# A change to a kernel

A Trainium2 kernel in raw Bass. Each change is traced through the code before it is run; then its result is given, and at the end why.

## The inputs

From the reference program:

~~~python
D_MODEL = 2048
BATCH = 1
SEQ = 256
DEPTH = 2
N_A_LAYERS = DEPTH // 2
N_B_LAYERS = DEPTH - N_A_LAYERS
S5_WIDTH = D_MODEL
S5_GROUP = 16
S5_GROUPS = S5_WIDTH // S5_GROUP
S5_STATE = 64
DT_MIN = 1e-3
DT_MAX = 1e-1
FOX_HEAD_DIM = 128
FOX_HEADS = D_MODEL // FOX_HEAD_DIM
FOX_WIDTH = FOX_HEADS * FOX_HEAD_DIM
Q_BLOCK = 128
RMS_EPS = 1e-6
NEG_INF = -1e30
F32 = jnp.float32
CHUNK = 64
EPS = 1e-6
NEG_INF_2 = -1e30
ROPE_BASE = 10000.0
RET_HEADS = 8
RET_DK = 128
RET_DV = 256
RET_QK_W = RET_HEADS * RET_DK
RET_V_W = RET_HEADS * RET_DV
MLA_HEADS = 16
MLA_Q_RANK = 512
MLA_KV_RANK = 512
MLA_NOPE = 128
MLA_ROPE = 64
MLA_DV = 128
MLA_V_W = MLA_HEADS * MLA_DV
N_BRANCH = 2
IN_SPLITS = (RET_QK_W, RET_QK_W, RET_V_W, RET_V_W, MLA_Q_RANK, MLA_KV_RANK, MLA_ROPE, MLA_V_W, N_BRANCH * D_MODEL)
D_IN = 2 * RET_QK_W + 2 * RET_V_W + MLA_Q_RANK + MLA_KV_RANK + MLA_ROPE + MLA_V_W + N_BRANCH * D_MODEL
_drawn_inputs = setup_inputs
def setup_inputs(seed=0):
    out = dict(first_inputs(seed))
    for name, value in second_inputs(seed + 1).items():
        if name != "x":
            out[name + "_2"] = value
    return out
def setup_inputs(seed=0):
    import zlib
    import numpy as np
    out = dict(_drawn_inputs(seed))
    spreads = {}
    factors = {'s5_a_re': 8.0,
     's5_b_glu': 8.0,
     'kv_norm': 3.648,
     'b_mod_2': 8.0,
     'g_norm_2': 8.0,
     'g_cq_2': 8.0,
     'g_ckv_2': 8.0,
     'w_uq_2': 5.787,
     'g_final_2': 2.82}
    for name, (base, spread) in spreads.items():
        noise = np.random.default_rng([zlib.crc32(name.encode()), seed]).standard_normal(out[name].shape)
        drawn = base * np.exp(spread * noise) if base else spread * noise
        out[name] = __import__('jax').numpy.asarray(drawn.astype(out[name].dtype))
    for name, factor in factors.items():
        out[name] = (out[name] * factor).astype(out[name].dtype)
    return out
~~~

## The kernel

This version passes the check below. Parts that the changes do not touch are left out, as marked.

~~~python
from contextlib import ExitStack
import math
import numpy as np
import concourse.bass as bass
from concourse import mybir
F32 = mybir.dt.float32
F32R = mybir.dt.float32r
I32 = mybir.dt.int32
ALU = mybir.AluOpType
ACT = mybir.ActivationFunctionType
AXX = mybir.AxisListType.X
P = 128
T = 256
# ... lines 14 to 21 left out
SG = 4
# ... lines 23 to 65 left out
TWO_PI_2 = float(np.float32(2 * math.pi - TWO_PI_1).view(np.uint32) & np.uint32(0xFFFFF000)) and \
    float((np.float32(2 * math.pi - TWO_PI_1).view(np.uint32) & np.uint32(0xFFFFF000)).view(np.float32))
TWO_PI_3 = float(np.float32(2 * math.pi - TWO_PI_1 - TWO_PI_2))
GELU_IN, GELU_CUBE = math.sqrt(2 / math.pi), 0.044715
NORMS = [("pre0", 1, D), ("post0", KT, D), ("mid", 4, D), ("post1", KT, D), ("pre_l0", 4, D), ("cq0", 1, 512), ("ckv0", 1, 512),
         ("pre_l1", KT, D), ("cq1", 1, 512), ("ckv1", 1, 512), ("final", KT, D)]
SPLITS = [("pre0", 4), ("gelu", 4), ("s5gated", 4), ("kv", 4), ("pre1", 4), ("foxgated", 4)] + \
# ... lines 73 to 82 left out
SPLIT_BEFORE = running(SPLITS)
STAGED_BEFORE = running([(n, g) for n, g in SPLITS if n[:-1] not in ("mlagated", "retgated") and n not in ("gelu", "foxgated")])
# ... lines 85 to 88 left out
def hybrid_program(nc, x_t, x_p, wstream, modstream, vecs, s5_adt, s5_b, s5_c, s5_cbd, fox_bf, positions,
                   eye, rope_inv, rope_swap, masks, decay, out):
    K = 1024
    BASE, TOP = 16512, 229344
    with ExitStack() as ctx:
# ... lines 94 to 108 left out
        xs = at("xs", [P, KT, 2, T], F32R, o_xs)
# ... lines 110 to 114 left out
        w1, w2, w3 = (at(f"w{i + 1}", [P, KT, T], F32, o_w[i]) for i in range(3))
# ... lines 116 to 118 left out
        ones_1 = at("ones_1", [P, 1], F32, take(32))
# ... lines 120 to 132 left out
        stat = at("stat", [P, 2, 8], F32, take(64))
# ... lines 134 to 136 left out
        s5braw = [at(f"s5braw{i}", [P, 2, PAIRS // SG, GC], F32, o_w[1] + i * 2 * K) for i in range(2)]
        cbd = at("cbd", [P, 2, PAIRS // SG, 2 * GC], F32, o_w[1] + 4 * K)
        bt = at("bt", [P, CH, 2, 4, P], F32, o_h)
        wgen = [at(f"wgen{i}", [P, 2, PAIRS // SG, 2, GC], F32, o) for i, o in
                enumerate((o_stg, o_stg + 4 * K, o_mod, o_mod + 4 * K))]
        k128 = at("k128", [P, CH, 4, P], F32, o_w[1] + 8 * K)
        wtmp = [at(f"wtmp{i}", [P, PAIRS // SG, GC], F32, o_mod + 8 * K + i * K) for i in range(2)]
        ptmp = [at(f"ptmp{i}", [P, PAIRS // SG, GC], F32, o_mod + 10 * K + i * K) for i in range(2)]
# ... lines 145 to 149 left out
        gtmp = [at(f"gtmp{i}", [P, 4, T], F32, o) for i, o in enumerate((o_mod + 8 * K, o_trig))]
# ... lines 151 to 167 left out
        bank = [ctx.enter_context(nc.psum_tensor(f"bank{i}", [P, 512], F32)) for i in range(6)]
# ... lines 169 to 171 left out
        def sem(name):
            if name not in sems:
                sems[name] = ctx.enter_context(nc.semaphore(name))
            return sems[name]
        raw_loaded = [sem(f"raw_loaded{i}") for i in range(RAW)]
        mod_loaded = [sem(f"mod_loaded{i}") for i in range(2)]
        (w_hi_done, w_lo_done, acc_done, acc_low_copied, acc_summed, mod_acc, mod_reduced, mod_added,
         x_staged, x_hi_done, x_lo_done, sq_done, sq_used, ms_ready, ms_rooted, rstd_ready, params_loaded,
         rope_swapped, rope_done) = map(sem, (
             "w_hi_done", "w_lo_done", "acc_done", "acc_low_copied", "acc_summed", "mod_acc", "mod_reduced",
             "mod_added", "x_staged", "x_hi_done", "x_lo_done", "sq_done", "sq_used", "ms_ready", "ms_rooted",
# ... lines 183 to 194 left out
        def group(buf):
            return lambda g: buf[:, 4 * g:4 * g + 4, :]
        def vcol(name):
            return lambda i: vec[:, VEC_AT[name] + i:VEC_AT[name] + i + 1]
        def stg_half(g):
            return stg[:, g % 2, :, :]
# ... lines 201 to 247 left out
        def group_pairs(g):
            return slice(PAIRS // SG * g, PAIRS // SG * (g + 1))
# ... lines 250 to 255 left out
        def twice(ap):
            return ap.rearrange("p k (a c) -> p k a c", a=1).to_broadcast([P, PAIRS // SG, 2, GC])
# ... lines 258 to 292 left out
        def _(pool):
            pool.memset(part[:, :], 1.0 / 256).then_inc(sem("ones_set"), 1)
            pool.memset(ones_1[:, :], 1.0).then_inc(sem("ones_set"), 1)
# ... lines 296 to 300 left out
            def later_power(g, d):
# ... lines 302 to 307 left out
                pool.tensor_tensor(out=w[:, 0, :, :, :], in0=twice(part_of(w, 0)), in1=twice(ptmp[0][:, :, :]), op=ALU.add)
                pool.tensor_tensor(out=w[:, 1, :, :, :], in0=twice(part_of(w, 1)), in1=twice(ptmp[1][:, :, :]), op=ALU.subtract
# ... lines 310 to 312 left out
            for g in range(SG):
# ... lines 314 to 316 left out
                if g + 2 < SG:
                    pool.dma_start(s5braw[g % 2][:, :, :, :], s5_b[:, :, group_pairs(g + 2), :]).then_inc(sem(f"b_again{g}"), 16)
                if g + 1 < SG:
                    pool.wait_ge(sem("k_done"), 4 * (g + 1))
                    pool.dma_start(cbd[:, :, :, :], s5_cbd[g + 1]).then_inc(sem("cbd_again"), 16)
            def half_lo(j):
# ... lines 323 to 325 left out
                pool.tensor_tensor(out=wlo[n % SPL][:, BW // 2:], in0=raw[n % RAW][:, BW // 2:],
                                   in1=whi[n % SPL][:, BW // 2:].bitcast(F32), op=ALU.subtract).then_inc(sem("w_lo_half"), 1)
            every = slice(0, PAIRS)
            def power_part(v, src, k, part):
# ... lines 330 to 335 left out
                elif part == 1:
                    link(pool.tensor_tensor(out=re, in0=re, in1=tmp, op=ALU.subtract))
# ... lines 338 to 340 left out
                else:
                    link(pool.tensor_tensor(out=im, in0=im, in1=tmp, op=ALU.add))
            for j in range(16):
                half_lo(j)
                if j == 0:
                    pool.wait_ge(sem("e_done"), 4 * SG)
                    pool.dma_start(craw[:, :, :, :], s5_c).then_inc(sem("c_loaded"), 16)
                    pool.wait_ge(sem("c_loaded"), 16)
                    pool.wait_ge(sem("k_done"), 4 * SG)
# ... lines 350 to 355 left out
            pool.wait_ge(sem("yi_done"), 8 * SG)
# ... lines 357 to 369 left out
        def _(act):
            link = linked(act, "act_step")
            def split_hi(n, s):
                slot = s % RAW
                act.wait_ge(raw_loaded[slot], n * 4 + (16 - 4 * slot))
                act.activation(whi[s % SPL][:, :], raw[slot][:, :], ACT.Copy).then_inc(w_hi_done, 1)
            def hi_piece(n, of, q):
# ... lines 377 to 379 left out
                ins = act.activation(whi[n % SPL][:, c], raw[n % RAW][:, c], ACT.Copy)
                ins.then_inc(w_hi_done if q == of - 1 else sem("w_hi_piece"), 1)
            def project(key, side=None):
                b0 = JOBS[key][0]
                def one(j, s):
                    piece, whole = pieces(key, j)
                    for t, par, _, q in tiles_of(key, j, s):
# ... lines 387 to 391 left out
                        act.activation(acctmp[:, par % 2, :], acc[par % 2][:, T:2 * T], ACT.Copy).then_inc(acc_low_copied, 1)
# ... lines 393 to 395 left out
            def square_tile(name, buf, ready, n0):
                def side(j):
# ... lines 398 to 400 left out
                    act.activation(stg_tiles[:, j % 8, :], buf[:, j, :], ACT.Square).then_inc(sq_done, 1)
                return side
            def squares(name, src, staging):
                for g in range(NSQUARES[name]):
                    if g >= 2:
                        act.wait_ge(sq_used, SQ_BEFORE[name] + g - 1)
                    act.activation(staging(g), src(g), ACT.Square).then_inc(sq_done, 1)
# ... lines 408 to 410 left out
            def split_x(name, src, dst, tiles):
                if tiles:
                    act.wait_ge(acc_done, tiles)
                for g in range(SPLIT_GROUPS[name]):
                    if name in STAGED_BEFORE:
                        act.wait_ge(x_staged, STAGED_BEFORE[name] + g + 1)
                    act.activation(dst[:, 4 * g:4 * g + 4, 0, :], src(g), ACT.Copy).then_inc(x_hi_done, 1)
# ... lines 418 to 421 left out
            def attend_slot(a0, k, heads):
                if k + 1 < heads:
                    i, a = k + 1, a0 + k + 1
                    act.wait_ge(sem("att_max"), a + 1)
                    for n, (lo, hi) in enumerate(((0, 128), (128, 384))):
                        last = act.activation(smx[:, i % 2, lo:hi], smx[:, i % 2, lo:hi], ACT.Exp,
                                              bias=stat[:, i % 2, 2 + n:3 + n], accum_out=stat[:, i % 2, 4 + n:5 + n])
                    last.then_inc(sem("att_exp"), 1)
                if 0 <= k - 1 < heads:
# ... lines 431 to 434 left out
                    act.activation(ptx[:, i % 2, :], bank[2][:, 0:384], ACT.Copy)
                    act.activation(vtx[:, i % 2, :], bank[3][:, 0:256], ACT.Copy).then_inc(sem("att_copied"), 1)
# ... lines 437 to 443 left out
            for g in range(4):
                act.wait_ge(x_loaded[g], 16)
                act.activation(group(w1)(g), group(h)(g), ACT.Square).then_inc(sem("pre0_square"), 1)
            root("pre0")
            split_hi(0, 0)
            split_x("pre0", stg_half, xs, 0)
            split_hi(1, 1)
            def take_e(g):
                act.wait_ge(sem("e_done"), 4 * (g + 1))
                for j in range(4):
                    act.activation(state[:, :, :, :].rearrange("p c r (q k j) -> p q j k r c", q=SG, j=4)[:, g, j, :, :, :],
                                   bank[j][:, :].rearrange("p (k r c) -> p k r c", k=4, r=2), ACT.Copy
                                   ).then_inc(sem("e_copied"), 1)
            def take_y(g):
                for b in range(2):
                    act.wait_ge(sem("y_done"), 2 * g + b + 1)
                    k = 4 * g + 2 * b
                    act.activation(w1[:, k:k + 2, :], bank[b][:, :].rearrange("p (a t) -> p a t", a=2), ACT.Copy
                                   ).then_inc(sem("y_copied"), 1)
            def take_b(g, i):
                d, r = divmod(i, 2)
                act.wait_ge(sem("b_turned"), 8 * g + i + 1)
                src = bank[4 + i % 2][:, :].rearrange("p (k n) -> p k n", k=4)
                for m in range(2):
                    last = act.activation(bt[:, d, r, :, 64 * m:64 * m + 64], src[:, :, 64 * m:64 * m + 64], ACT.Copy,
                                          scale=half_mask(m))
                last.then_inc(sem("bt_ready"), 1)
            def take_k(g):
                act.wait_ge(sem("k_done"), 4 * (g + 1))
                for j in range(4):
                    rows = slice(32 * j, 32 * j + 32)
                    src = bank[2][rows, :].rearrange("p (d k c) -> p d k c", d=CH, k=4)
                    for m in range(2):
                        last = act.activation(k128[rows, :, :, 32 * j + GC * m:32 * j + GC * m + GC],
                                              src[:, :, :, GC * m:GC * m + GC], ACT.Copy, scale=half_mask(m, rows))
                last.then_inc(sem("k_copied"), 1)
            act.wait_ge(params_loaded, 80)
            act.wait_ge(sem("k_zeroed"), 1)
            def u_side(j):
                g, i = divmod(j, 4)
                if i == 0 and g:
                    take_e(g - 1)
                if i == 1 and g:
                    take_y(g - 1)
                take_b(g, 2 * i)
                take_b(g, 2 * i + 1)
                if i == 3:
                    take_k(g)
            project((None, "u"), side=u_side)
            def z_side(j):
                if j == 0:
                    take_e(SG - 1)
                if j == 1:
                    take_y(SG - 1)
# ... lines 498 to 531 stand in the diff
                act.wait_ge(acc_summed, JOBS[(None, "glu")][1] + 4 * g + 4)
                for i in range(4 * g, 4 * g + 4):
                    last = act.activation(w3[:, i, :], w3[:, i, :], ACT.Sigmoid, bias=vcol("b_glu")(i))
                last.then_inc(sem("glu_gate"), 1)
            def glu_side(j):
                if j < 4:
                    if j >= 2:
                        act.wait_ge(sem("z_used"), j - 1)
                    act.activation(stg_half(j), group(w2)(j), ACT.Sigmoid).then_inc(sem("z_gate"), 1)
                elif j % 4 == 0:
                    glu_gate(j // 4 - 1)
            project((None, "glu"), side=glu_side)
            glu_gate(3)
            split_x("s5gated", group(w1), xs, JOBS[(None, "s5out")][1])
            project((None, "s5out"), side=square_tile("post0", w3, acc_summed, JOBS[(None, "s5out")][1]))
            root("post0")
            for g in range(4):
                if g >= 2:
                    act.wait_ge(sq_used, SQ_BEFORE["mid"] + g - 1)
                act.wait_ge(sem("residual"), g + 1)
                act.activation(stg_half(g), group(h)(g), ACT.Square).then_inc(sq_done, 1)
            root("mid")
            split_x("kv", stg_half, xs, JOBS[(None, "k")][1])
            project((None, "k"))
            act.wait_ge(x_lo_done, SPLIT_BEFORE["kv"] + 4)
            act.dma_start(posi[:, :], positions).then_inc(sem("positions_loaded"), 16)
            def trig_side(j):
                if j in (5, 7):
                    kind = (j - 5) // 2
                    act.wait_ge(sem("trig_arg"), kind + 1)
                    act.activation(trig[:, kind, 0, :], trig[:, kind, 0, :], ACT.Sin)
                    act.activation(trig[:, kind, 1, :], trig[:, kind, 1, :], ACT.Sin).then_inc(sem("trig_ready"), 1)
            project((None, "v"), side=trig_side)
            project((None, "f"))
            split_x("pre1", stg_half, xs, JOBS[(None, "q")][1])
            def forget(j):
                if j == 0:
                    act.wait_ge(sem("forget_in"), 1)
                    link(act.activation(fcum[0:FOX_H, 1, :], fcum[0:FOX_H, 0, :], ACT.Abs))
                    act.activation(fcum[0:FOX_H, 1, :], fcum[0:FOX_H, 1, :], ACT.Exp, scale=-1.0).then_inc(sem("forget_exp"), 1)
                if j == 1:
                    act.wait_ge(sem("forget_1p"), 1)
                    act.activation(fcum[0:FOX_H, 1, :], fcum[0:FOX_H, 1, :], ACT.Ln).then_inc(sem("forget_ln"), 1)
            project((None, "q"), side=forget)
            act.wait_ge(acc_summed, JOBS[(None, "foxz")][1])
            for g in range(4):
                act.activation(group(w3)(g), group(w3)(g), ACT.Copy, scale=FOX_SCALE).then_inc(sem("q_scaled"), 1)
            attend_slot(0, -1, FOX_H)
            def z_gate(g):
# ... lines 581 to 583 left out
                act.activation(zsig[:, :, :], group(w1)(g), ACT.Sigmoid).then_inc(sem("silu_gate"), 1)
# ... lines 585 to 592 left out
            for g in range(4):
                act.wait_ge(sem("silu_used"), g + 1)
                act.activation(xs[:, 4 * g:4 * g + 4, 0, :], group(w3)(g), ACT.Copy).then_inc(x_hi_done, 1)
            project((None, "foxout"), side=square_tile("post1", w1, acc_summed, JOBS[(None, "foxout")][1]))
            root("post1")
            for l in range(2):
                silu0, gates0 = 4 + 8 * l, 8 * l
                if l == 0:
                    for g in range(4):
# ... lines 602 to 604 left out
                        act.activation(stg_half(g), group(h)(g), ACT.Square).then_inc(sq_done, 1)
# ... lines 606 to 609 left out
                split_x(f"pre_l{l}", stg_half, xs, JOBS[(l, "rq")][1])
# ... lines 611 to 613 left out
                def ret_side(j):
                    if j % 2 == 0:
# ... lines 616 to 619 left out
                        act.activation(rvt[:, i % 2, :, :], bank[2 + i % 2][:, :].rearrange("p (a e) -> p a e", a=2), ACT.Copy
                                       ).then_inc(sem("ret_values"), 1)
                project((l, "ga"), side=ret_side)
                def norm_side(j):
                    g = j // 4
                    if j % 4 == 0:
                        act.wait_ge(sem("gn_centred"), 4 * l + g + 1)
                        act.activation(stg_half(0), group(w2)(g), ACT.Square).then_inc(sem("gn_squared"), 1)
# ... lines 628 to 630 left out
                    if j % 4 == 2:
                        act.activation(group(w3)(g), group(w3)(g), ACT.Sigmoid).then_inc(sem("ga_gate"), 1)
# ... lines 633 to 637 left out
                def silu_side(j):
# ... lines 639 to 643 left out
                    act.activation(stg_half(j), group(w1)(j), ACT.Sigmoid).then_inc(sem("silu_gate"), 1)
                project((l, "cq"), side=silu_side)
                def cq_side(j):
# ... lines 647 to 649 left out
                    if j == 1:
                        squares(f"cq{l}", lambda g: cqr[:, :, :], lambda g: stg_half(0))
                    if j == 2:
                        root(f"cq{l}")
                        act.wait_ge(sem("residual_away"), 16 * (l + 1))
                        split_x(f"cq{l}", lambda g: cqr[:, :, :], cqs, 0)
                project((l, "ckv"), side=cq_side)
                project((l, "kr"))
                def mg_side(j):
                    if j == 0:
                        squares(f"ckv{l}", lambda g: ckr[:, :, :], lambda g: stg_half(0))
                    if j == 1:
                        root(f"ckv{l}")
                        split_x(f"ckv{l}", lambda g: ckr[:, :, :], cks, 0)
                    if j % 4 == 3:
# ... lines 665 to 668 left out
                        act.activation(stg_half(g), group(w2)(g), ACT.Sigmoid).then_inc(sem("silu_gate"), 1)
# ... lines 670 to 678 left out
                for g in range(4):
                    act.wait_ge(sem("att_stored"), a0 + 4 * g + 4)
                    act.activation(xs[:, 4 * g:4 * g + 4, 0, :], group(w2)(g), ACT.Copy).then_inc(x_hi_done, 1)
                def back_side(j):
                    if j < 4:
                        act.activation(group(w3)(j), group(w3)(j), ACT.Sigmoid).then_inc(sem("gb_gate"), 1)
                    if j == 0:
                        act.wait_ge(sem("gated_away"), 16 * (l + 1))
                        act.wait_ge(x_lo_done, SPLIT_BEFORE[f"mlagated{l}"] + 4)
# ... lines 688 to 692 left out
                split_x(f"retgated{l}", group(w2), xs, JOBS[(l, "retproj")][1])
# ... lines 694 to 698 left out
                split_x(f"merged{l}", group(w1), xs, JOBS[(l, "out")][1])
# ... lines 700 to 703 left out
        def _(dve):
            link = linked(dve, "dve_step")
            def split_lo(n, s, shared=False):
# ... lines 707 to 710 left out
                dve.tensor_tensor(out=wlo[s % SPL][:, c], in0=raw[s % RAW][:, c], in1=whi[s % SPL][:, c].bitcast(F32),
                                  op=ALU.subtract).then_inc(w_lo_done, 1)
            hi_pieces = [0]
            def lo_piece(n, of, q):
# ... lines 715 to 720 left out
                ins = dve.tensor_tensor(out=wlo[n % SPL][:, c], in0=raw[n % RAW][:, c], in1=whi[n % SPL][:, c].bitcast(F32),
                                        op=ALU.subtract)
                if q == of - 1:
                    ins.then_inc(w_lo_done, 1)
            def project(key, dest, rows=P, side=None, turn=lambda ap: ap):
# ... lines 726 to 731 left out
                def one(j, s):
                    if mod is not None:
                        dve.wait_ge(mod_loaded[s % 2], j * 8 + (8 * (mod * MOD_STEPS - s % 2) + 16))
                        dve.wait_ge(mod_acc, j + (1 + (MOD_STEPS + 1) * mod))
                        dve.scalar_tensor_tensor(out=modacc[:, :], in0=modw[s % 2][:, :],
                                                 scalar=cact[:, bass.ds(j, 1)] if not isinstance(j, int) else cact[:, j:j + 1],
                                                 in1=modacc[:, :], op0=ALU.mult, op1=ALU.add).then_inc(mod_acc, 1)
                    piece, whole = pieces(key, j)
                    for t, par, jt, q in tiles_of(key, j, s):
# ... lines 741 to 743 left out
                        dve.tensor_tensor(out=dest(jt), in0=turn(acc[par % 2][0:rows, 0:T]), in1=turn(acctmp[0:rows, par % 2, :]),
                                          op=ALU.add).then_inc(acc_summed, 1)
# ... lines 746 to 748 left out
                if mod is not None:
# ... lines 750 to 752 left out
                    dve.tensor_tensor(out=modv[l][:, 8 * c:8 * c + 8], in0=bank[5][:, 0:8], in1=vec[:, b:b + 8],
                                      op=ALU.add).then_inc(mod_added, 1)
                    dve.wait_ge(mod_added, mod + 1)
            def rms(name):
                dve.wait_ge(sq_used, SQ_BEFORE[name] + NSQUARES[name])
                dve.tensor_scalar(rstd[:, :], bank[0][:, 0:T], 256 / OVER[name], EPS, ALU.mult, ALU.add
# ... lines 759 to 762 left out
            def split_x(name, src, dst, g):
                dve.wait_ge(x_hi_done, SPLIT_BEFORE[name] + g + 1)
                dve.tensor_tensor(out=dst[:, 4 * g:4 * g + 4, 1, :], in0=src(g), in1=dst[:, 4 * g:4 * g + 4, 0, :].bitcast(F32),
                                  op=ALU.subtract).then_inc(x_lo_done, 1)
            normed = [0]
            def norm_split(name, src, scale, shift=None, staged=stg_half, dst=xs, first=0, stage_only=False):
                n, g0 = SPLIT_GROUPS[name], SPLIT_BEFORE[name]
                for g in range(2 if stage_only else n + 1):
                    if first <= g < n:
                        if g >= 2:
                            dve.wait_ge(x_lo_done, g0 + g - 1)
                        for k in range(4):
                            ins = dve.scalar_tensor_tensor(out=staged(g)[:, k, :], in0=src[:, 4 * g + k, :], scalar=scale(4 * g + k),
# ... lines 776 to 779 left out
                        if shift is not None:
                            for k in range(4):
                                dve.wait_ge(sem("norm_scaled"), normed[0] - 3 + k)
                                ins = dve.tensor_scalar(staged(g)[:, k, :], staged(g)[:, k, :], shift(4 * g + k), None, ALU.add)
                        ins.then_inc(x_staged, 1)
                    if g >= 1 and not stage_only:
                        split_x(name, staged, dst, g - 1)
            def add_normed(src, scale, total):
                for g in range(5):
                    for i in range(4 * g, 4 * g + 4) if g < 4 else ():
                        dve.scalar_tensor_tensor(out=src[:, i, :], in0=src[:, i, :], scalar=scale(i), in1=rstd[:, :],
                                                 op0=ALU.mult, op1=ALU.mult).then_inc(sem("post_scaled"), 1)
                    if g:
                        dve.wait_ge(sem("post_scaled"), KT * total + 4 * g)
                        dve.tensor_tensor(out=group(h)(g - 1), in0=group(h)(g - 1), in1=group(src)(g - 1), op=ALU.add
                                          ).then_inc(sem("residual"), 1)
                dve.wait_ge(sem("residual"), 4 * total + 4)
            def reduce_angle(dst, src, k, quarter):
                link(dve.tensor_scalar(k, src, 1 / (2 * math.pi), 0.25 if quarter else 0.0, ALU.mult, ALU.add))
                link(dve.tensor_scalar(k, k, MAGIC, None, ALU.add))
                link(dve.tensor_scalar(k, k, MAGIC, None, ALU.subtract))
                link(dve.scalar_tensor_tensor(out=dst, in0=k, scalar=-TWO_PI_1, in1=src, op0=ALU.mult, op1=ALU.add))
                link(dve.scalar_tensor_tensor(out=dst, in0=k, scalar=-TWO_PI_2, in1=dst, op0=ALU.mult, op1=ALU.add))
                link(dve.scalar_tensor_tensor(out=dst, in0=k, scalar=-TWO_PI_3, in1=dst, op0=ALU.mult, op1=ALU.add))
                if quarter:
                    link(dve.tensor_scalar(dst, dst, math.pi / 2, None, ALU.add))
                return dve.tensor_scalar(dst, dst, PI, -PI, ALU.min, ALU.max)
            def tt(out_, a, b, op):
                return dve.tensor_tensor(out=out_, in0=a, in1=b, op=op)
            def rope(u, swapped, x, tmp, kind, n):
# ... lines 810 to 813 left out
                tt(x, x, tmp, ALU.add).then_inc(rope_done, 1)
            def attend_slot(a0, k, heads, scale, kind, finish):
                if k + 1 < heads:
# ... lines 817 to 820 left out
                    link(dve.scalar_tensor_tensor(out=smx[:, i % 2, :], in0=bank[i % 2][:, 0:384], scalar=scale,
                                                  in1=mask[:, kind, :], op0=ALU.mult, op1=ALU.add))
                    dve.reduce_max(stat[:, i % 2, 0:1], smx[:, i % 2, 0:128], AXX)
                    link(dve.reduce_max(stat[:, i % 2, 1:2], smx[:, i % 2, 128:384], AXX))
                    dve.tensor_scalar(stat[:, i % 2, 2:4], stat[:, i % 2, 0:2], -1.0, None, ALU.mult).then_inc(sem("att_max"), 1)
                if 0 <= k < heads:
                    i, a = k, a0 + k
                    dve.wait_ge(sem("att_exp"), a + 1)
                    link(dve.reciprocal(stat[:, i % 2, 6:8], stat[:, i % 2, 4:6]))
                    dve.tensor_scalar(smx[:, i % 2, 0:128], smx[:, i % 2, 0:128], stat[:, i % 2, 6:7], None, ALU.mult)
                    dve.tensor_scalar(smx[:, i % 2, 128:384], smx[:, i % 2, 128:384], stat[:, i % 2, 7:8], None, ALU.mult
# ... lines 832 to 850 left out
            link(dve.tensor_scalar(S[6], abr, 1.0, None, ALU.subtract))
            tt(S[7], ar, ar, ALU.mult)
            link(tt(S[8], ai, ai, ALU.mult))
            link(tt(S[7], S[7], S[8], ALU.add))
# ... lines 855 to 857 left out
            link(tt(S[8], S[8], S[9], ALU.add))
# ... lines 859 to 861 left out
            link(tt(S[9], S[9], S[10], ALU.subtract))
            link(tt(C[1], S[9], S[7], ALU.mult))
            half = lambda a: w1[:, 2 * a:2 * a + 2, :]
            for g in range(1, 4):
                dve.wait_ge(sem("pre0_square"), g + 1)
                link(tt(group(w1)(0), group(w1)(0), group(w1)(g), ALU.add))
            tt(half(0), half(0), half(1), ALU.add).then_inc(sq_done, 1)
# ... lines 869 to 879 left out
            def first_power(g):
# ... lines 881 to 886 left out
                else:
                    dve.wait_ge(x_lo_done, SPLIT_BEFORE["pre0"] + 4)
                complex_mul(wgen[0], b0, cr, b1, nci, nci, cr, ALU.add, ALU.subtract).then_inc(sem("s5_w0"), 1)
                dve.wait_ge(sem("s5_w0"), g + 1)
            def second_power(g):
                ps = group_pairs(g)
                ar_, ai_ = s5_const(2, ps), s5_const(3, ps)
                complex_mul(wgen[1], once(wgen[0], 1), ai_, once(wgen[0], 0), ar_, ar_, ai_, ALU.add, ALU.subtract
# ... lines 895 to 901 left out
            tt(C[4], C[4], S[0], ALU.subtract)
# ... lines 903 to 910 left out
            tt(C[6], C[6], S[1], ALU.subtract)
            tt(C[7], C[7], S[2], ALU.add)
            tt(C[8], C[8], S[3], ALU.subtract)
# ... lines 914 to 916 left out
            def skip(g):
                dve.wait_ge(sem("k_copied"), g + 1)
                for k in range(4):
                    last = dve.scalar_tensor_tensor(out=k128[:, 0, k, :], in0=ident[:, :], scalar=vcol("s5_d")(4 * g + k),
                                                    in1=k128[:, 0, k, :], op0=ALU.mult, op1=ALU.add)
                last.then_inc(sem("k_skip"), 1)
            def u_side(j):
                g, i = divmod(j, 4)
                if i == 0:
                    if g:
                        skip(g - 1)
                        second_power(g)
                if i == 3 and g + 1 < SG:
                    first_power(g + 1)
            project((None, "u"), lambda j: tile(w1, j), side=u_side)
            same, cross = s5c[:, 8:10, :], s5c[:, 10:12, :]
            hsame, hcross = s5c[:, 12:14, :], s5c[:, 14:16, :]
            scanned = sem("s5_scanned")
            def scan_step(c):
                prev, now, n0 = state[:, c - 1, :, :], state[:, c, :, :], 4 * (c - 1)
                if n0:
                    dve.wait_ge(scanned, n0)
                tt(hsame, same, prev, ALU.mult).then_inc(scanned, 1)
                tt(hcross, cross, prev[:, ::-1, :], ALU.mult).then_inc(scanned, 1)
                dve.wait_ge(scanned, n0 + 1)
                tt(hsame, hsame, now, ALU.add).then_inc(scanned, 1)
                dve.wait_ge(scanned, n0 + 3)
                tt(now, hsame, hcross, ALU.add).then_inc(scanned, 1)
            dve.wait_ge(sem("k_done"), 4 * SG)
            def z_side(j):
                if j == 7:
                    dve.wait_ge(sem("y_done"), 2 * SG)
                if j == 0:
                    skip(SG - 1)
                    dve.wait_ge(sem("e_copied"), 4 * SG)
                first = 1 + 63 * j // 16
                for c in range(first, 1 + 63 * (j + 1) // 16):
                    scan_step(c)
            project((None, "z"), lambda j: tile(w2, j), side=z_side)
            dve.wait_ge(sem("c_sigmoid"), 1)
            tt(cact[:, :], cact[:, :], vec[:, VEC_AT["c"]:VEC_AT["c"] + KT], ALU.mult).then_inc(sem("cact_ready"), 1)
            def y_add(g):
                dve.wait_ge(sem("yi_done"), 8 * (g + 1))
                for b in range(2):
                    k = 4 * g + 2 * b
                    y = later(w1[:, k:k + 2, :].rearrange("p a t -> p (a t)"))
                    for m in range(2):
                        part_ = later(ybank[g % 2][m][b][:, :])
                        last = dve.scalar_tensor_tensor(out=y, in0=part_, scalar=half_mask(m), in1=y, op0=ALU.mult, op1=ALU.add)
# ... lines 966 to 1000 stand in the diff
                tt(group(w1)(g), group(w1)(g), group(w3)(g), ALU.mult).then_inc(x_staged, 1)
            def glu_side(j):
# ... lines 1003 to 1010 stand in the diff
                    glu_mul(j // 4 - 1)
            project((None, "glu"), lambda j: tile(w3, j), side=glu_side)
            glu_mul(3)
            for g in range(4):
                dve.wait_ge(x_staged, STAGED_BEFORE["s5gated"] + g + 1)
                split_x("s5gated", group(w1), xs, g)
            project((None, "s5out"), lambda j: tile(w3, j).rearrange("p (c s) -> p s c", s=CH),
                    turn=lambda ap: ap.rearrange("p (s c) -> p s c", s=CH))
            rms("post0")
            dve.wait_ge(sem("x_back"), 16)
            add_normed(w3, vcol("norm_post0"), 0)
            rms("mid")
            norm_split("kv", h, vcol("kv_norm"))
            link(dve.memset(fcum[:, :, :], 0.0))
            link(dve.memset(fcum[0:FOX_H, 3, :], 1.0))
            project((None, "k"), lambda j: tile(w1, j))
            def trig_side(j):
                if j == 3:
                    dve.wait_ge(sem("positions_loaded"), 16)
                    link(dve.tensor_copy(angs[0][:, :], posi[:, :]))
                if j in (4, 6):
                    kind = (j - 4) // 2
                    link(dve.tensor_scalar(angs[1][:, :], angs[0][:, :], invf[:, kind:kind + 1], None, ALU.mult))
                    link(reduce_angle(trig[:, kind, 1, :], angs[1][:, :], angs[2][:, :], False))
                    reduce_angle(trig[:, kind, 0, :], angs[1][:, :], angs[2][:, :], True).then_inc(sem("trig_arg"), 1)
            project((None, "v"), lambda j: tile(w2, j), side=trig_side)
            norm_split("pre1", h, vcol("norm_pre1"), stage_only=True)
            project((None, "f"), lambda j: krope[0:FOX_H, :], rows=FOX_H)
            F = [fcum[0:FOX_H, i, :] for i in range(5)]
            def forget(j):
                if j == 0:
                    dve.tensor_scalar(F[0], krope[0:FOX_H, :], bfv[:, :], None, ALU.add).then_inc(sem("forget_in"), 1)
                    dve.wait_ge(sem("forget_exp"), 1)
                    dve.tensor_scalar(F[1], F[1], 1.0, None, ALU.add).then_inc(sem("forget_1p"), 1)
                if j == 1:
                    link(dve.tensor_scalar(F[0], F[0], 0.0, None, ALU.min))
                    dve.wait_ge(sem("forget_ln"), 1)
                    link(tt(F[0], F[0], F[1], ALU.subtract))
                    link(dve.tensor_tensor_scan(out=F[2], data0=F[3], data1=F[0], initial=0.0, op0=ALU.mult, op1=ALU.add))
                    dve.tensor_scalar(F[4], F[2], -1.0, None, ALU.mult).then_inc(sem("cum_ready"), 1)
            norm_split("pre1", h, vcol("norm_pre1"), first=2)
            project((None, "q"), lambda j: tile(w3, j), side=forget)
            dve.wait_ge(sem("masks_loaded"), 16)
            def silu_mul(base, g, z, gate, x):
                dve.wait_ge(sem("silu_gate"), base + g + 1)
                link(tt(gate, gate, z, ALU.mult))
                tt(x, x, gate, ALU.mult).then_inc(sem("silu_used"), 1)
            def fox_slot(k):
                attend_slot(0, k, FOX_H, 1.0, 0, lambda i, o: dve.tensor_copy(w3[:, i, :], o))
            def z_mul(g):
                dve.wait_ge(sem("att_stored"), 4 * g + 4)
                silu_mul(0, g, group(w1)(g), zsig[:, :, :], group(w3)(g))
# ... lines 1063 to 1071 left out
            for g in range(4):
                dve.wait_ge(sem("silu_used"), g + 1)
                split_x("foxgated", group(w3), xs, g)
# ... lines 1075 to 1077 left out
            for l in range(2):
                silu0 = 4 + 8 * l
                mv = modv[l]
                link(dve.tensor_scalar(gsc[:, :], mv[:, KT:2 * KT], 1.0, None, ALU.add))
# ... lines 1082 to 1114 left out
                def norm_side(j):
                    g = j // 4
                    n = 4 * l + g + 1
                    if j % 4 == 0:
                        dve.wait_ge(sem("gn_mean"), n)
                        mean = bank[0][:, :].rearrange("p (a b t) -> p a b t", a=2, b=1).to_broadcast([P, 2, 2, T])
                        tt(pair(group(w2)(g)), pair(group(w2)(g)), mean, ALU.subtract).then_inc(sem("gn_centred"), 1)
                    if j % 4 == 1:
                        dve.wait_ge(sem("gn_var"), n)
                        dve.tensor_scalar(vst, bank[1][:, :].rearrange("p (a t) -> p a t", a=2), EPS, None, ALU.add
                                          ).then_inc(sem("gn_eps"), 1)
                    if j % 4 == 2:
# ... lines 1127 to 1129 left out
                        tt(pair(group(w2)(g)), pair(group(w2)(g)), vb, ALU.mult).then_inc(sem("gn_normed"), 1)
                project((l, "rg"), lambda j: tile(w1, j), side=norm_side)
                dve.wait_ge(sem("gn_normed"), 4 * l + 4)
                project((l, "cq"), lambda j: tile(cqr, j),
                        side=lambda j: silu_mul(silu0, j, group(w1)(j), stg_half(j), group(w2)(j)))
# ... lines 1135 to 1139 left out
                def mg_side(j):
# ... lines 1141 to 1145 left out
                    if j % 4 == 3:
                        g = j // 4
                        dve.wait_ge(sem("silu_gate"), silu0 + 4 + g + 1)
                        tt(group(w2)(g), group(w2)(g), stg_half(g), ALU.mult).then_inc(sem("silu_used"), 1)
# ... lines 1150 to 1169 left out
                for g in range(4):
                    split_x(f"mlagated{l}", group(w2), xs, g)
                project((l, "mlaproj"), lambda j: tile(w1, j))
                dve.wait_ge(sem("gated_back"), 16 * (l + 1))
                for g in range(4):
                    split_x(f"retgated{l}", group(w2), xs, g)
                dve.wait_ge(acc_summed, JOBS[(l, "retproj")][1])
                def merge_side(j):
                    if j < 4:
                        dve.wait_ge(sem("gb_gate"), 4 * l + j + 1)
                        tt(group(w1)(j), group(w1)(j), group(w3)(j), ALU.mult).then_inc(sem("mla_weighed"), 1)
# ... lines 1181 to 1183 left out
                    if j >= 8:
# ... lines 1185 to 1188 left out
                        ins = tt(two(w1), two(w1), two(w3), ALU.add)
# ... lines 1190 to 1194 left out
                for g in range(4):
                    dve.wait_ge(sem("merged_half"), 4 * l + g + 1)
                    dve.wait_ge(x_staged, STAGED_BEFORE[f"merged{l}"] + g + 1)
                    split_x(f"merged{l}", group(w1), xs, g)
                dve.wait_ge(sem("residual_back"), 16 * (l + 1))
                def residual_side(j):
                    dve.wait_ge(acc_summed, JOBS[(l, "out")][1] + j + 1)
                    dve.scalar_tensor_tensor(out=h[:, j, :], in0=w2[:, j, :], scalar=mv[:, 2 * KT + j:2 * KT + j + 1],
                                             in1=h[:, j, :], op0=ALU.mult, op1=ALU.add).then_inc(sem("h_updated"), 1)
# ... lines 1204 to 1211 left out
        def _(pe):
            def project(key, x_split, fresh=None, cols=P, kts=KT, side=None, before_mod=None):
                b0 = JOBS[key][0]
                def one(j, s):
                    pe.wait_ge(w_lo_done, j + (b0 + 1))
                    w = (b0 + s) % SPL
                    for t, par, _, q in tiles_of(key, j, s):
                        if positive(j, t - 1):
                            pe.wait_ge(acc_summed, t - 1)
                        for k in range(kts):
                            if fresh and isinstance(j, int) and j == 0 and q == 0 and k % 4 == 0:
                                pe.wait_ge(x_lo_done, SPLIT_BEFORE[fresh] + k // 4 + 1)
# ... lines 1224 to 1230 left out
                if key in MOD_JOBS:
# ... lines 1232 to 1235 left out
                    for j in range(MODW // P):
                        for q in range(4):
                            rows = slice(32 * q, 32 * q + 32)
                            mm = pe.matmul(bank[5][rows, j:j + 1], modacc[:, j * P + 32 * q:j * P + 32 * q + 32], ones_1[:, :],
# ... lines 1240 to 1337 left out
                    if k % 2:
                        mm.then_inc(sem("y_done"), 1)
            def u_side(j):
                g, i = divmod(j, 4)
                if i == 0 and g:
                    ends(g - 1)
                if i == 1 and g:
                    within(g - 1)
                if j == 0:
                    pe.wait_ge(params_loaded, 80)
                turn_b(g, 2 * i)
                turn_b(g, 2 * i + 1)
                if i == 3:
                    kernels(g)
            project((None, "u"), xs, fresh="pre0", side=u_side)
            def z_side(j):
                if j == 0:
                    ends(SG - 1)
                if j == 1:
                    within(SG - 1)
            project((None, "z"), xs, side=z_side)
            def spread(s, r, p, m):
                if (r, p, m) == (0, 0, 1):
                    return vedge[64:P, s, 0, :]
                if (r, p, m) == (1, PAIRS - 1, 0):
                    return vedge[0:64, s, 1, :]
                at_p = (r * PAIRS + p - m) * GC
                return vgen[s][64 * m:64 * m + 64, :, :, :].rearrange("q r p c -> q (r p c)")[:, at_p:at_p + 2 * GC]
            def across(g):
                if g >= 2:
                    pe.wait_ge(sem("y_full"), g - 1)
                for k in range(4):
                    for s in range(CH):
                        at_k = (k % 2 * CH + s) * NCH
                        for r in range(2):
                            for j in range(4):
                                for m in range(2):
                                    rows = slice(64 * m, 64 * m + 64)
                                    p = 16 * g + 4 * k + j
                                    mm = pe.matmul(ybank[g % 2][m][k // 2][32 * j:32 * j + 32, at_k + 1:at_k + NCH],
                                                   spread(s, r, p, m), state[rows, 0:NCH - 1, r, p],
                                                   start=(r == 0), stop=(r == 1))
                                    if k == 3 and s == CH - 1 and r == 1:
                                        mm.then_inc(sem("yi_done"), 1)
            pe.wait_ge(acc_summed, 32)
            pe.wait_ge(sem("y_copied"), 2 * SG)
            pe.wait_ge(sem("v_ready"), 1)
            pe.wait_ge(sem("s5_scanned"), 4 * (NCH - 1))
            for g in range(SG):
                across(g)
            project((None, "glu"), xs, fresh="gelu")
            project((None, "s5out"), xs, fresh="s5gated", side=sum_side("post0"))
            sum_tile("post0", KT - 1)
            pe.wait_ge(ms_ready, NORM_NO["post0"] + 1)
            rms("mid", stg_half)
            project((None, "k"), xs, fresh="kv")
            project((None, "v"), xs)
            project((None, "f"), xs, cols=FOX_H)
            project((None, "q"), xs, fresh="pre1")
            pe.wait_ge(sem("q_scaled"), 4)
            pe.wait_ge(sem("cum_ready"), 1)
            def fox_scores(i, b):
                sel = ident[:, i:i + 1]
                for n, (lo, m) in enumerate(((0, P), (P, T))):
                    o = b[:, lo:lo + m]
                    pe.matmul(o, w3[:, i, n * P:(n + 1) * P], w1[:, i, 0:m], start=True, stop=False)
                    pe.matmul(o, fcum[:, 2, n * P:(n + 1) * P], sel.to_broadcast([P, m]), start=False, stop=False)
                    mm = pe.matmul(o, sel.to_broadcast([P, P]), fcum[:, 4, 0:m], start=False, stop=True)
                return mm
            pe.wait_ge(mod_added, 5)
            fox_slot = lambda k: attend_slot(0, k, FOX_H, fox_scores, lambda i: w2[:, i, :])
            fox_slot(-1)
            project((None, "foxz"), xs, side=fox_slot, before_mod=(sem("att_stored"), FOX_H - 2))
            fox_slot(FOX_H)
            pe.wait_ge(mod_added, 6)
            fox_slot(FOX_H + 1)
            project((None, "foxout"), xs, fresh="foxgated", side=sum_side("post1"))
            sum_tile("post1", KT - 1)
            for l in range(2):
                if l == 0:
                    pe.wait_ge(ms_ready, NORM_NO["pre_l0"])
                    rms("pre_l0", stg_half)
                project((l, "rq"), xs, fresh=f"pre_l{l}")
                project((l, "rk"), xs)
                def rope_side(j):
                    if j % 2:
                        u = j // 2
                        if u == 0:
                            pe.wait_ge(acc_summed, JOBS[(l, "rv")][1])
                        if u >= 4:
                            pe.wait_ge(rope_done, ROPE_L * l + u - 3)
                        rope(bank[u % 4][:, :], w1[:, 2 * u:2 * u + 2, :], 0)
                project((l, "rv"), xs, side=rope_side)
                def ret_score(i):
                    r = RET_H * l + i
                    if i >= 2:
                        pe.wait_ge(sem("ret_decayed"), r - 1)
                    q, k, b = w1[:, i, :], w1[:, RET_H + i, :], bank[i % 2]
                    pe.matmul(b[:, 0:T], k[:, 0:P], q, start=True, stop=True)
                    pe.matmul(b[:, T:384], k[:, P:T], q[:, P:T], start=True, stop=True).then_inc(sem("ret_scores"), 1)
# ... lines 1438 to 1469 left out
                def norm_side(j):
                    g = j // 4
                    if j % 4 == 0:
                        pe.wait_ge(sem("ret_stored"), RET_H * (l + 1))
                        src, b, done = group(w2)(g), bank[0], sem("gn_mean")
                    elif j % 4 == 1:
                        pe.wait_ge(sem("gn_squared"), 4 * l + g + 1)
                        src, b, done = stg_half(0), bank[1], sem("gn_var")
# ... lines 1478 to 1486 left out
                project((l, "ckv"), xs, side=lambda j: rms(f"cq{l}", lambda g: stg_half(0)) if j == 2 else None)
                project((l, "kr"), xs)
                def mg_side(j):
                    if j == 1:
                        rms(f"ckv{l}", lambda g: stg_half(0))
# ... lines 1492 to 1574 left out
def lay_out(x, norm_pre, norm_post, s5_w_in, s5_a_re, s5_a_im, s5_log_dt, s5_b_re, s5_b_im, s5_c_re, s5_c_im, s5_d,
# ... lines 1576 to 1598 left out
    a["s5_cbd"] = np.ascontiguousarray(cbd.reshape(P, 2, SG, PAIRS // SG, 2 * GC).transpose(2, 0, 1, 3, 4))
# ... lines 1600 to 1634 left out
~~~

## The check

Each version is built for the chip and then run in the instruction-level simulator with its race detector on. The run must end, and the outputs must be finite and agree with the reference within bounds. A version can fail by a data race, a semaphore race, a deadlock, NaN or inf, wrong values, a read of memory that it has not written, or a refusal by the build. The simulator fills memory that was never written with NaN and refuses most reads of bytes that still belong to an earlier tile. The race detector takes semaphore waits and drains, with what follows from them, as order. Queue order serves between TensorE's matmuls and transposes, except in the row-tile case below; on another engine it does not order a compute instruction's write after an earlier compute instruction's read, whatever the distance. It also counts as data races, when nothing orders them, two engines on one PSUM bank and 32-partition quadrant, reads included; two matmuls from different row tiles of one tiling mode into one bank and quadrant; and two Pool instructions in which different Q7 cores both read or both write the same 16 partitions, the cores being counted from each operand's start partition. A wait on an engine's compute instruction covers its earlier compute instructions. Most reads of SBUF or PSUM bytes last written under another tensor's name are refused, padding included.

## Change 1, to the kernel above

~~~diff
--- before.py
+++ after.py
@@ -498,34 +498,21 @@
                 if j == 8:
                     act.activation(cact[:, :], vec[:, VEC_AT["c"]:VEC_AT["c"] + KT], ACT.Sigmoid).then_inc(sem("c_sigmoid"), 1)
                 if j == 15:
-                    act.activation(stat[:, 0, 0:1], ones_1[:, :], ACT.Tanh)
+                    act.activation(stat[:, 0, 0:1], ones_1[:, :], ACT.Gelu_apprx_tanh)
             act.wait_ge(sem("ones_set"), 2)
             project((None, "z"), side=z_side)
-            def gelu_square(g):
+            def gelu(g):
                 act.wait_ge(sem("y_full"), g + 1)
-                if g >= 2:
-                    act.wait_ge(sem("gelu_done"), g - 1)
-                act.activation(gtmp[g % 2][:, :, :], group(w1)(g), ACT.Square, scale=math.sqrt(GELU_CUBE)
-                               ).then_inc(sem("gelu_squared"), 1)
-            def gelu_tanh(g):
-                act.wait_ge(sem("gelu_arg"), g + 1)
-                act.activation(gtmp[g % 2][:, :, :], gtmp[g % 2][:, :, :], ACT.Tanh, scale=GELU_IN).then_inc(sem("gelu_tanh"), 1)
+                act.activation(group(w1)(g), group(w1)(g), ACT.Gelu_apprx_tanh).then_inc(sem("gelu_done"), 1)
             def gelu_hi(g):
                 act.wait_ge(sem("gelu_done"), g + 1)
-                act.activation(xs[:, 4 * g:4 * g + 4, 0, :], group(w1)(g), ACT.Copy, scale=0.5).then_inc(x_hi_done, 1)
+                act.activation(xs[:, 4 * g:4 * g + 4, 0, :], group(w1)(g), ACT.Copy).then_inc(x_hi_done, 1)
             act.wait_ge(acc_done, 32)
-            gelu_square(0)
-            gelu_square(1)
-            gelu_tanh(0)
-            gelu_square(2)
-            gelu_tanh(1)
-            gelu_hi(0)
-            gelu_square(3)
-            gelu_tanh(2)
-            gelu_hi(1)
-            gelu_tanh(3)
-            gelu_hi(2)
-            gelu_hi(3)
+            gelu(0)
+            for g in range(1, SG):
+                gelu(g)
+                gelu_hi(g - 1)
+            gelu_hi(SG - 1)
             act.wait_ge(sem("yi_done"), 8 * SG)
             act.dma_start(mask[:, :, :], masks).then_inc(sem("masks_loaded"), 16)
             def glu_gate(g):
@@ -966,35 +953,12 @@
                         if m == 0:
                             link(last)
                 last.then_inc(sem("y_full"), 1)
-            def gelu_arg(g):
-                dve.wait_ge(sem("gelu_squared"), g + 1)
-                dve.scalar_tensor_tensor(out=gtmp[g % 2][:, :, :], in0=gtmp[g % 2][:, :, :], scalar=1.0, in1=group(w1)(g),
-                                         op0=ALU.add, op1=ALU.mult).then_inc(sem("gelu_arg"), 1)
-            def gelu_twice(g):
-                dve.wait_ge(sem("gelu_tanh"), g + 1)
-                dve.scalar_tensor_tensor(out=group(w1)(g), in0=gtmp[g % 2][:, :, :], scalar=1.0, in1=group(w1)(g),
-                                         op0=ALU.add, op1=ALU.mult).then_inc(sem("gelu_done"), 1)
-            def gelu_lo(g):
-                dve.wait_ge(x_hi_done, SPLIT_BEFORE["gelu"] + g + 1)
-                dve.scalar_tensor_tensor(out=xs[:, 4 * g:4 * g + 4, 1, :], in0=group(w1)(g), scalar=0.5,
-                                         in1=xs[:, 4 * g:4 * g + 4, 0, :].bitcast(F32), op0=ALU.mult, op1=ALU.subtract
-                                         ).then_inc(x_lo_done, 1)
             y_add(0)
             y_add(1)
-            gelu_arg(0)
-            y_add(2)
-            gelu_arg(1)
-            gelu_twice(0)
-            y_add(3)
-            gelu_arg(2)
-            gelu_twice(1)
-            gelu_lo(0)
-            gelu_arg(3)
-            gelu_twice(2)
-            gelu_lo(1)
-            gelu_twice(3)
-            gelu_lo(2)
-            gelu_lo(3)
+            for g in range(SG):
+                split_x("gelu", group(w1), xs, g)
+                if g + 2 < SG:
+                    y_add(g + 2)
             dve.wait_ge(sem("cact_ready"), 1)
             def glu_mul(g):
                 dve.wait_ge(sem("glu_gate"), g + 1)
@@ -1003,8 +967,7 @@
                 if j < 4:
                     dve.wait_ge(sem("z_gate"), j + 1)
                     link(tt(stg_half(j), stg_half(j), group(w2)(j), ALU.mult))
-                    dve.scalar_tensor_tensor(out=group(w1)(j), in0=group(w1)(j), scalar=0.5, in1=stg_half(j),
-                                             op0=ALU.mult, op1=ALU.mult).then_inc(sem("z_used"), 1)
+                    tt(group(w1)(j), group(w1)(j), stg_half(j), ALU.mult).then_inc(sem("z_used"), 1)
                 if j == 4:
                     dve.wait_ge(sem("z_used"), 4)
                 if j in (5, 9, 13):
~~~

### Trace

1. The hunks, in the diff's order.
 - ACT `z_side`, `j == 15`: the warming activation into `stat[:, 0, 0:1]` becomes `Gelu_apprx_tanh`.
 - ACT GELU: `gelu_square` and `gelu_tanh` go. `gelu(g)` works in place on `group(w1)(g)` and raises `gelu_done`. `gelu_hi` loses `scale=0.5`. The call order is new.
 - DVE GELU: `gelu_arg`, `gelu_twice` and `gelu_lo` go. `split_x("gelu", group(w1), xs, g)` alternates with `y_add(g + 2)`. The `gtmp` buffers and semaphores `gelu_squared`, `gelu_arg` and `gelu_tanh` have no printed user left.
 - DVE `glu_side`: the multiply into `group(w1)(j)` loses its 0.5.

2. The warming line. It reads `ones_1`, which Pool writes under `sem("ones_set")`, and writes one column of `stat`. The wait `act.wait_ge(sem("ones_set"), 2)` stands before `project((None, "z"), side=z_side)`, so it precedes the side call. Later softmax code rewrites `stat[..., 0:1]` with `reduce_max` before using it. Only the function name differs, with the same operands. Closed.

3. Is the function legal, and does it fit a table set? Operands are FP32 SBUF in and out, with immediate scale and bias. The Trainium skill's page on ScalarE lists a gelu_apprx_tanh set separate from the plain gelu one, and has the compiler insert the loads. A NEFF may use at most eight sets. The printed functions are Sigmoid, Exp, Ln, Sin, Square, Abs, Copy and the new one, plus whatever the unprinted `root` uses. Even one set for each expensive function gives about six. The Trainium skill does not say how the simulator evaluates this function; that remains a small uncertainty.

4. Algebra. Old: Square with scale sqrt(0.044715) gives 0.044715·y²; `gelu_arg` gives (that + 1)·y; Tanh with scale sqrt(2/π); `gelu_twice` gives (tanh + 1)·y, which is twice the tanh-form GELU. Three consumers halved it: `gelu_hi`, `gelu_lo` and `glu_side`. New: `w1` holds the tanh-form GELU itself. `gelu_hi` copies it unscaled, `split_x` computes `src(g)` minus hi, and `tt(group(w1)(j), group(w1)(j), stg_half(j), ALU.mult)` carries no half. Is any half left over? `glu_mul` is only `w1 * w3`, unchanged. All three halves went together, so the values agree.

5. Could the new alternation deadlock? DVE order: Y0, Y1, S0, Y2, S1, Y3, S2, S3. ACT order: G0, G1, H0, G2, H1, G3, H2, H3.
 - Y0 needs `yi_done` 8 and Y1 needs 16. PE's `across(0)` and `across(1)` wait on no `y_full`. Each `across` raises `yi_done` by 2·... with k=3, s=CH-1, r=1 over j=0..3 and m=0..1, which is 8. That matches.
 - G0 waits `y_full` 1, G1 waits 2, and both come from Y0 and Y1.
 - H0 waits `gelu_done` 1, from G0. S0 waits `x_hi_done` at `SPLIT_BEFORE["gelu"] + 1` = 5, from H0.
 - `across(2)` waits `y_full` 1 and `across(3)` waits 2, so `yi_done` reaches 32 without S0.
 - Y2 (24) gives `y_full` 3; G2 needs 3. H0 stands before G2, so S0 can pass before G2 needs Y2.
 - H1 gives 6; S1 passes; Y3 gives `y_full` 4; G3 passes. H1 stands before G3. H2, H3, S2 and S3 follow with 7 and 8.
 No cycle exists. `act.wait_ge(acc_done, 32)` before G0 needs only the u and z jobs, which PE finishes before `across`.

6. Races on `w1`. Y(g) ends with `last.then_inc(sem("y_full"), 1)`. Its b=0 final write has no link, but a wait on the later b=1 instruction covers earlier ones on DVE. G(g) therefore starts after all of Y(g)'s reads and writes, so its in-place write is ordered. G(g) followed by H(g)'s read is a read-after-write on ACT; `act.wait_ge(sem("gelu_done"), g + 1)` orders it. S(g) on DVE reads `w1` after `x_hi_done`, and that ACT increment covers G(g) as well. While Y2 runs, ACT may be in G1 or H1: groups 2 and 1 are disjoint tiles 8..11 and 4..7. Clean.

7. Races on `xs`. H(g) writes half 0 of the group after `acc_done` 32, so PE's u and z reads are finished. S(g) writes half 1 after `x_hi_done`, which follows that same wait on ACT, so PE's reads are covered there too. S reads half 0 written by H under the same wait. PE's `glu` with `fresh="gelu"` waits `x_lo_done` at 5, 6, 7, 8, all raised once by S0..S3 because `split_x` increments once. The counts in `SPLIT_BEFORE` are unchanged.

8. Does `glu_side` now write `w1` too early? ACT's reads of group j by H(j) are covered by DVE's wait in S(j). DVE's own reads in S(j) were formerly in `gelu_lo(j)`; a write on DVE after a read on DVE is not ordered by the queue. ACT's `z_gate` increment is awaited first, and the in-place `stg_half` multiply is linked: `link(tt(stg_half(j), ...))`. A wait on that later DVE instruction covers the earlier S(j), so the read is finished before the write to `group(w1)(j)`. The body of `linked` is not printed; its use after dependent steps shows a wait. Closed.

9. Semaphores. `gelu_done` moves from DVE increments to ACT increments, four either way, in queue order with one incrementing engine. Its printed waiters are only `gelu_hi`. The removed wait on `gelu_done` by `gelu_square` guarded `gtmp`, which no longer exists in use. A waiter of `gelu_squared`, `gelu_arg` or `gelu_tanh` in an omitted line cannot be excluded, but nothing printed waits on them.

10. Order lost through removed waits. ACT formerly learned of DVE up to `gelu_twice(3)`; now it learns up to Y3 through `y_full` 4. Between those, DVE touched only `gtmp`, `w1` and `xs`. The mask DMA still follows `act.wait_ge(sem("yi_done"), 8 * SG)`, and Y3's uses of `half_mask` and `ybank` are covered by `y_full`. DVE formerly learned of ACT through `x_hi_done` 8, which S3 still awaits. No printed reader depended on the removed writes to `gtmp`, so no stale or unwritten byte becomes readable.

11. Weighing. No certain fault appears. The riskiest new access is the in-place activation on `group(w1)(g)`, beside DVE's split of the same tile; `act.wait_ge(sem("y_full"), g + 1)` closes one side and the `x_hi_done` wait in `split_x` the other. The remaining doubt is the simulator's rendering of `Gelu_apprx_tanh` and any unprinted waiter. The forecast is that the version passes.

Verdict before the run: it passes the check (chance of passing: 83 in 100).

### Result

The version failed with a data race.

~~~text
PsumBankConflict: PSUM bank conflict (core 0): DVE READ(acc0) and the earlier PE WRITE(acc0) both use PSUM bank 0, partitions 0-31, and nothing orders them: the earlier instruction is PE instruction #3282 and engine DVE is only synchronized with PE instructions through #3266.
Prior Instruction I-13579 :  PE Matmult out=[dt.float32@acc0_set:[[512, 128], [1, 256]]] in=[dt.float32r@xs_50_set+3584:[[8192, 128], [1, 256]], dt.float32r@wlo0_57_set+896:[[2048, 128], [1, 128]]] start_tensor_calc=False stop_tensor_calc=False tile_size=(128, 128) tile_position=(0, 0) 
Current Instruction I-5398 : DVE TensorScalarPtr wait:S[dve_step]>=48 out=[dt.float32@w1_62_set+3073:[[4096, 128], [64, 8], [1, 63]]] in=[dt.float32@acc0_set+1:[[512, 128], [64, 8], [1, 63]], dt.float32@invf_79_set+3:[[4, 128], [1, 1]], dt.float32@w1_62_set+3073:[[4096, 128], [64, 8], [1, 63]]] op0=AluOpType.mult reverse0=False op1=AluOpType.add reverse1=False apply_transpose=False is_tensor_scalar_addr=False is_scalar_tensor_tensor=True is_tensor_tensor_scan=False negate_second_output=False 
~~~

## Trying a fix

The message sets a DVE read of `acc0` against PE #3282, a write there. The read's output `w1`+3073 is element 1 of tile 12: `y_add(3)`, b=0, so `acc0` likely stands in `ybank[1]`. The write reads `xs`+3584 = 7·512, tile 7's high half: the `glu` job, released by `x_lo_done` from S1. DVE knows PE only through #3266, likely `across(3)`'s end. Formerly `y_add(3)` preceded `gelu_lo(0)`, so `x_lo_done` also told PE that the banks were read. In the new loop S0 and S1 precede `y_add(3)`, and `split_x` releases `glu` too early. PE must wait for `y_full` 4 before `glu`. A wait there covers every `ybank` and keeps the new alternation, which moving `y_add` would undo.

~~~diff
--- before.py
+++ after.py
@@ -1349,4 +1349,5 @@
             for g in range(SG):
                 across(g)
+            pe.wait_ge(sem("y_full"), SG)
             project((None, "glu"), xs, fresh="gelu")
             project((None, "s5out"), xs, fresh="s5gated", side=sum_side("post0"))
~~~

The fourth `y_full` follows all of `y_add(3)`, so every `glu` matmul comes after DVE's last bank read. No cycle arises: `y_add(3)` needs `across(3)`, which PE has already issued, and S0 and S1, which need only ACT's first groups. `y_full` ends at 4, so the count is reachable. What remains is a second fault hidden by the first, such as a left-out waiter or the simulator's value for `Gelu_apprx_tanh`; neither looks likely. Chance of passing: 87 in 100.

The patched version passed the check.

The run confirms the added `y_full` wait; nothing ran on a chip. It cures the fault, giving up the overlap of `glu`'s first matmuls with `y_add(3)`. Issuing `y_add(2)` and `y_add(3)` before the loop is another place, so "PE must wait" is too strong. S0 and S1 "need only ACT's first groups" is false: H1 follows G2, which needs Y2. Still no cycle arises. The definition of `ybank` is left out, but the message bears out what the try marked likely: it names `acc0` as the input of the step that writes tile 12 of `w1`, and in the printed `y_add(3)` that input is a member of `ybank[1]`.

## Why change 1 failed

The deciding rule is the check's: two engines on one PSUM bank and quadrant need an order, reads included. The old program had it only through the place of `y_add` in DVE's queue. The Trainium skill's PSUM page makes such an overlap a chip error too, returning wrong data. Matmuls of `glu` could also overwrite sums not yet read, so results on a chip could be wrong.

The trace in hindsight. Step 10 went wrong. It asked what order the removed waits had given ACT and DVE, and said "Y3's uses of `half_mask` and `ybank` are covered by `y_full`". That covers ACT's waits; PE, in the failing version, had no `y_full` wait after `across(3)`, which the patched version adds. Step 7 listed PE's `x_lo_done` waits but tested them against `xs` alone, not against the PSUM that `glu` writes. Step 5 had already written out S0 before Y2 and Y3. Step 11 inherited the gap: its remaining doubt was not only the simulator's `Gelu_apprx_tanh` and an unprinted waiter, since the banks that `glu` writes had not been checked.

Step 6 has a harmless slip: while Y2 runs, ACT can be in neither G1 nor H1, because S0 has awaited H0, which follows G1, and H1 follows G2, which needs Y2. Its conclusion about `w1` stands.

The overlap could be derived. `ybank[g % 2][m][k // 2]` has 2·2·2 = 8 members, and each member's read spans 8·64 = 512 fp32 columns, one whole bank. They are double-buffered and live together, so they fill all eight PSUM banks, the two beyond the six named `bank` included. `pe.wait_ge(acc_summed, 32)` before `across` points the same way. The algebra and the deadlock order in steps 4 and 5 stand.

To carry over. When a change moves a semaphore's increments earlier among an engine's instructions, list what every waiter on it inherited from the old position, including reads of PSUM banks that the waiter's engine reuses. Count buffer members against the eight banks to see whether they must share banks with the accumulators.
